# A change to a kernel

A Trainium2 kernel in raw Bass. Each change is traced through the code before it is run; then its result is given, and at the end why.

## The inputs

From the reference program:

~~~python
D_MODEL = 1024
BATCH = 1
SEQ = 512
DEPTH = 2
D_MIX = D_MODEL
W_CONV = D_MIX // 4
W_GLA = D_MIX // 4
W_MLA = D_MIX // 4
W_CFM = D_MIX // 4
SC_WIDTH = 3
GLA_HEADS = 4
GLA_DV = W_GLA // GLA_HEADS
GLA_DK = GLA_DV // 2
GLA_LOWRANK = 16
GLA_TAU = 16.0
GLA_CHUNK = 64
MLA_HEADS = 4
MLA_V_DIM = W_MLA // MLA_HEADS
MLA_NOPE = 64
MLA_ROPE = 32
MLA_Q_RANK = 256
MLA_KV_RANK = 128
ROPE_BASE = 10000.0
Q_BLOCK = 128
CFM_WIDTH = 31
D_FF = 2816
FFN_CONV_WIDTH = 3
DN_ALPHA = (2.0 * DEPTH) ** 0.25
DN_BETA = (8.0 * DEPTH) ** -0.25
EPS = 1e-5
SPLIT_SIZES = (
    W_CONV, W_CONV, W_CONV,
    GLA_HEADS * GLA_DK, GLA_HEADS * GLA_DK, W_GLA, W_GLA,
    GLA_LOWRANK, GLA_LOWRANK,
    MLA_Q_RANK, MLA_KV_RANK, MLA_ROPE,
    2 * W_CFM,
)
D_IN = sum(SPLIT_SIZES)
DEPTH_2 = 1
CTX_LEN = 256
GRID_W = 64
MIX_W = 2 * D_MODEL
SSD_HEADDIM = 64
SSD_W = 3 * MIX_W // 4
SSD_HEADS = SSD_W // SSD_HEADDIM
SSD_GROUPS = 4
SSD_HPG = SSD_HEADS // SSD_GROUPS
SSD_STATE = 128
def setup_inputs(seed=0):
    out = dict(first_inputs(seed))
    for name, value in second_inputs(seed + 1).items():
        if name != "x":
            out[name + "_2"] = value
    return out
def setup_inputs(seed=0):
    import zlib
    import numpy as np
    out = dict(_drawn_inputs(seed))
    spreads = {}
    factors = {'b_gla_a': 8.0,
     'g_gla_head': 6.704,
     'g_mla_q': 6.305,
     'g_mla_kv': 4.272,
     'g_cfm_ln': 5.17,
     'b_cfm_ln': 4.92,
     'g_branch': 3.417,
     'ctx_2': 7.158,
     'c_ctx_2': 8.0,
     'b_mod_2': 2.88,
     'norm1_w_2': 5.312,
     'norm2_w_2': 3.384,
     'conv_b_2': 21.996,
     'd_skip_2': 35.232,
     'ssd_norm_w_2': 6.205,
     'pool_scale_2': 2.799,
     'router_b_2': 6.975,
     'b1_2': 24.877,
     'b2_2': 64.0,
     'final_norm_w_2': 8.148}
    for name, (base, spread) in spreads.items():
        noise = np.random.default_rng([zlib.crc32(name.encode()), seed]).standard_normal(out[name].shape)
        drawn = base * np.exp(spread * noise) if base else spread * noise
        out[name] = jnp.asarray(drawn.astype(out[name].dtype))
    for name, factor in factors.items():
        out[name] = (out[name] * factor).astype(out[name].dtype)
    return out
~~~

## The kernel

This version passes the check below. Parts that the changes do not touch are left out, as marked.

~~~python
from contextlib import ExitStack
import numpy as np
import concourse.bass as bass
from concourse import mybir
P = 128
T = 512
TB = T // P
D = 1024
KD = D // P
DEPTH = 2
D_FF = 2816
KF = D_FF // P
HEADS = 4
DK = 32
DV = 64
NOPE = 64
ROPE = 32
# ... lines 18 to 30 left out
GROUPS = 4
# ... lines 32 to 34 left out
SSD_W = SSD_HEADS * HEAD_W
GW = HPG * HEAD_W
XC = SSD_W // P
# ... lines 38 to 55 left out
TILE = 1024
TWO_PI = 2.0 * np.pi
WORK = 26016
# ... lines 59 to 74 left out
def offsets(spec, start=0):
    out, at = {}, start
# ... lines 77 to 86 left out
PROJ = ["a0", "a1", "gate0", "gate1", "misc", "ckv", "cq0", "cq1", "q", "k",
        "b0", "b1", "c0", "c1", "h0", "h1", "gg0", "gg1"]
SLOT = {n: i for i, n in enumerate(PROJ)}
# ... lines 90 to 93 left out
class Count:
# ... lines 95 to 98 left out
    def up(self, *names):
        self.n += 1
        for name in names:
            self.note(*name)
        return 1
    def all_but(self, last):
        return max(self.n - last, 0)
    def close(self):
        self.found[("per_turn", self.key)] = (self.key, self.n)
def build(nc, io, marks, found):
    with ExitStack() as ctx:
# ... lines 110 to 113 left out
        pe_done, act_done, dve_done = sem("pe_done"), sem("act_done"), sem("dve_done")
# ... lines 115 to 145 left out
        sq = sb("sq", [P, KD, T])
# ... lines 147 to 150 left out
        rstd = sb("rstd", [P, 2, T])
# ... lines 152 to 157 left out
        work = sb("work", [P, WORK])
        def const(name):
            a, n = CONST_AT[name]
            return consts[:, a:a + n]
        def col(l, name, i=0):
            a = COMMON_AT[name][0] if l is None else at_ + l * LAYER_N + LAYER_AT[name][0]
            return cols[:, a + i:a + i + 1]
# ... lines 165 to 170 left out
        place = [0]
# ... lines 172 to 177 left out
        def parts(name, n, t):
            region(n * t)
            return nc.alloc_sbuf_tensor_at(name, [P, n, t], F32R, offset=work_at + 4 * (place[0] - n * t))
        proj = rows(len(PROJ))
        vtok = rows(TB, MIX)
        mixer_start = place[0]
        kc = rows(HEADS)
        qc = rows(HEADS)
# ... lines 186 to 190 left out
        turned_at = place[0]
        turned = rows(2)
        place[0] = turned_at
        qdiag = region(2 * HEADS * T).rearrange("p (d j n) -> p d j n", d=2, j=TB)
        kdec = work[:, mixer_start + 10 * T:mixer_start + 14 * T].rearrange("p (d i s) -> p d i s", d=2, i=NSUB)
        amat23 = work[:, mixer_start + 14 * T:mixer_start + 22 * T].rearrange("p (h j t) -> p h j t", h=2, j=TB)
        place[0] = mixer_start
        dtmp = rows(2)
        khat = region(4 * P).rearrange("p (d r s) -> p d r s", d=2, r=2)
        qhat = region(4 * T).rearrange("p (d r t) -> p d r t", d=2, r=2)
# ... lines 201 to 206 stand in the diff
        ubuf = rows(4, T + 2)
        cbuf = rows(4)
        gbuf = rows(2)
        h_hi, h_lo = parts("h_hi", KD, T), parts("h_lo", KD, T)
# ... lines 211 to 215 left out
        place[0] = 0
        xtok = rows(TB, SSD_W)
        btok = rows(TB, GROUPS * P)
        y_start = place[0]
        xctx = rows(CB, SSD_W)
        bctx = rows(CB, GROUPS * P)
        place[0] = y_start
        ytok = rows(TB, SSD_W)
        states = rows(2, SSD_W)
        xw_at = place[0]
        xw, xs = region(SSD_W), region(SSD_W)
        seg_at = place[0]
# ... lines 228 to 255 left out
        place[0] = 0
# ... lines 257 to 299 left out
        def when(*name):
            return marks[name][1] if marks is not None else 1
        def reached(*name):
            return (sems[marks[name][0]], marks[name][1]) if marks is not None else (pe_done, 1)
# ... lines 304 to 315 left out
        def _(sp):
# ... lines 317 to 330 left out
            def load(e, t, signal, count):
                if t < 2 * KD:
                    src = io["w1"][bass.ds(e * KD + t % KD, 1)].rearrange("a p n -> p (a n)")
                    src = src[:, t // KD * TILE:(t // KD + 1) * TILE]
                else:
                    src = io["w2"][bass.ds(e * KD + t - 2 * KD, 1)].rearrange("a p n -> p (a n)")
                sp.wait_ge(signal, count)
                sp.dma_start(ring[:, t % RING, :], src).then_inc(s_tile[t % RING], 16)
# ... lines 339 to 358 left out
            sp.wait_ge(dve_done, when("normed", ("final",), KD - 1))
# ... lines 360 to 362 left out
        def _(pool):
# ... lines 364 to 368 left out
            for l in range(DEPTH):
                pool.wait_ge(dve_done, when("query", l, HEADS - 1))
                nc.gpsimd.memset(qdiag, 0.0).then_inc(pool_done, did.up(("qdiag_zero", l)))
                pool.wait_ge(act_done, when("exps", l, HEADS * TB - 1))
                nc.gpsimd.memset(kdec[:, 0], 0.0).then_inc(pool_done, did.up(("kdec_zero", l, 0)))
                pool.wait_ge(pe_done, when("full", "turn", l, HEADS * TB - 1))
# ... lines 375 to 377 left out
            pool.wait_ge(act_done, when("norm_out", ("ln2", DEPTH - 1), KD - 1))
# ... lines 379 to 384 left out
            for half in range(2):
                for at, name, n in ((0, "b1", 2 * D), (2 * D, "b2", D)):
                    pool.dma_start(biases_raw[half * 32:half * 32 + 32, at:at + n], io[name]).then_inc(s_bias, 16)
# ... lines 388 to 393 left out
            for half in range(2):
                r = slice(half * 32, half * 32 + 32)
                nc.gpsimd.tensor_copy(two_idents[r, :], const("ident")[r, r]).then_inc(pool_done, did.up())
# ... lines 397 to 469 left out
        def _(pe):
# ... lines 471 to 473 left out
            def bank(*name):
                b = state["job"] % 8
                state["job"] += 1
                if holder[b] is not None:
                    pe.wait_ge(*reached("free", *holder[b]))
                holder[b] = name
                found[("bank",) + name] = ("bank", b)
                return banks[b]
            def mm(out, l, r, start, stop, *full):
                ins = nc.tensor.matmul(out, l, r, start=start, stop=stop)
                if full:
                    ins.then_inc(pe_done, did.up(("full",) + full))
                elif state["pending"]:
                    ins.then_inc(s_used, state["pending"])
                    state["pending"] = 0
# ... lines 489 to 494 left out
            def tile():
                if state["stream"] == MOD_AT:
                    state["stream"] += 6 * KD
                state["stream"] += 1
                return loaded(state["stream"] - 1)
            def modulation(part):
                out = bank("mod", part)
                first, n = MOD_PARTS[part]
                assert state["mod"] == first
                pe.wait_ge(act_done, when("csil"))
                for m in range(n):
                    w = loaded(MOD_AT + first + m).rearrange("p (k m) -> p k m", m=P)
                    for k in range(KD):
                        mm(out[:, 2 * m:2 * m + 2], w[:, k, :], csil[:, 2 * k:2 * k + 2], k == 0, k == KD - 1,
                           *(("mod", part) if (m, k) == (n - 1, KD - 1) else ()))
                    used()
                state["mod"] += n
            def used(n=1):
                state["pending"] += n
            def chunks(name, lhs, rhs, n, m=P, width=T, ready=None):
                out = bank(*name)
                for k in range(n):
                    if ready:
                        pe.wait_ge(*reached(*ready, k))
                    mm(out[0:m, 0:width], lhs(k), rhs(k), k == 0, k == n - 1, *(name if k == n - 1 else ()))
            def norm(tag, src, at, n, ones, center=True, width=T):
                if center and tag[0] in ("in", "cfm"):
                    pe.wait_ge(dve_done, when("norm_in", tag))
                    chunks(("mean", tag), lambda k: ones, lambda k: src[:, k, :], n)
                if ("mean", tag) in MOD_PARTS:
                    modulation(("mean", tag))
                chunks(("var", tag), lambda k: ones, lambda k: squares(width)[:, at + k, :], n, width=width,
                       ready=("square", tag))
                if ("var", tag) in MOD_PARTS:
                    modulation(("var", tag))
            def running(kind, tag, src, k, ready):
                if k == 0:
                    state[kind] = bank(kind, tag)
                pe.wait_ge(*reached(*ready, k))
# ... lines 534 to 553 left out
            ident, ones, ones_mix, ones_d = const("ident"), const("ones"), const("ones_mix"), const("ones_d")
            norm(("in",), xT, 0, KD, ones_d)
            for l in range(DEPTH):
# ... lines 557 to 568 left out
                pe.wait_ge(dve_done, when("normed", ("kv", l), 0))
# ... lines 570 to 574 left out
                pe.wait_ge(dve_done, when("normed", ("q", l), 1))
# ... lines 576 to 582 left out
                def scores(i):
                    pe.wait_ge(dve_done, when("query", l, i // TB))
                    chunks(("score", l, i), lambda k: qc[0:96, i // TB, i % TB * P:(i % TB + 1) * P],
                           lambda k: kc[0:96, i // TB, :], 1)
                def values(name, vals, probs_of, h):
                    o = DV * (h % 2)
                    out = bank(*name)
                    for s in range(TB):
                        mm(out[o:o + DV, :], vals[:, s, h * DV:(h + 1) * DV], probs_of(s), s == 0, s == TB - 1,
# ... lines 592 to 594 left out
                pe.wait_ge(act_done, when("key_nope", l, HEADS - 1))
                pe.wait_ge(act_done, when("mv_kept", l, TB - 1))
                scores(0)
                for i in range(HEADS * TB):
                    if i + 1 < HEADS * TB:
# ... lines 600 to 603 left out
                    out = bank("turn", l, i)
                    for s in range(TB):
                        ins = nc.tensor.transpose(out[:, s * P:(s + 1) * P], probs[:, i % 2, s * P:(s + 1) * P], ident)
                    ins.then_inc(pe_done, did.up(("full", "turn", l, i)))
                    if i % TB == TB - 1:
                        h = i // TB
# ... lines 610 to 615 stand in the diff
                        out = bank("gdiag", l, j, d)
# ... lines 617 to 622 stand in the diff
                    for h in range(HEADS):
                        out = bank("goff", l, j, h)
                        hp = slice(DK * h, DK * (h + 1))
                        if j > 0:
                            mm(out[:, 0:j * P], khat[hp, 1, j % 2, :], qhat[hp, 1, j % 2, 0:j * P], True, True,
                               *(("goff", l, j, h) if j == TB - 1 else ()))
                        if j < TB - 1:
                            mm(out[:, (j + 1) * P:T], khat[hp, 0, j % 2, :], qhat[hp, 0, j % 2, (j + 1) * P:T],
# ... lines 631 to 633 left out
                    if j == 1:
                        modulation(("gla", l))
                    if j >= 2:
                        project(l, ("gg0", "gg1")[j - 2])
# ... lines 638 to 654 stand in the diff
                running("mean", ("ln1", l), xT, KD - 1, ("norm_in", ("ln1", l)))
                norm(("ln1", l), xT, 0, KD, ones_d)
                first = state["stream"]
                def split_tile(t):
# ... lines 659 to 663 left out
                def three(out, hi, lo, x_hi, x_lo, at, k, start, stop, *full):
                    w = slice(at * P, (at + 1) * P)
                    mm(out[:], hi[:, w], x_hi[:, k, :], start, False)
                    mm(out[:], lo[:, w], x_hi[:, k, :], False, False)
                    mm(out[:], hi[:, w], x_lo[:, k, :], False, stop, *full)
                def first_pair():
                    (hi0, lo0), (hi1, lo1) = split_tile(0), split_tile(1)
                    outs = [bank("up", l, 0, v) for v in range(2)]
                    for v, hi in enumerate((hi0, hi1)):
                        for k in range(KD):
                            if v == 0:
                                pe.wait_ge(act_done, when("h_hi", l, k))
                            mm(outs[v][:], hi[:, k * P:(k + 1) * P], h_hi[:, k, :], k == 0, False)
                    for v, lo in enumerate((lo0, lo1)):
# ... lines 678 to 688 left out
                def up(t, c, v):
                    hi, lo = split_tile(t)
                    pe.wait_ge(dve_done, when("w_lo", l, t))
                    out = bank("up", l, c, v)
                    for k in range(KD):
                        three(out, hi, lo, h_hi, h_lo, k, k, k == 0, k == KD - 1,
                              *(("up", l, c, v) if k == KD - 1 else ()))
                    did.note("split_used", l, t)
                    used()
# ... lines 698 to 739 left out
            chunks(("dt_of", "x"), lambda k: w[:, k, 0:DT_W], lambda k: xT[:, k, :], KD, DT_W,
                   ready=("norm_out", ("x1",)))
            chunks(("dt_of", "c"), lambda k: w[:, k, 0:DT_W], lambda k: hc[:, k, :], KD, DT_W, CTX,
                   ready=("norm_out", ("ctx1",)))
# ... lines 744 to 787 left out
            for s, (d, kind, b) in enumerate(SCAN):
# ... lines 789 to 823 left out
                for g in range(GROUPS):
                    src = (btok if kind == "x" else bctx)[:, b, g * P:(g + 1) * P]
# ... lines 826 to 856 left out
            chunks(("router",), lambda k: w[:, k, 0:EXPERTS], lambda k: xT[:, k, :], KD, EXPERTS,
                   ready=("norm_out", ("x2",)))
# ... lines 859 to 978 left out
            for m in range(KD):
                out = bank("sums", m)
                for b in range(TB):
                    ins = nc.tensor.transpose(out[:, b * P:(b + 1) * P], h2[:, b, m * P:(m + 1) * P], ident)
                ins.then_inc(pe_done, did.up(("full", "sums", m)))
            norm(("final",), None, 0, KD, ones_d, center=False)
        @block.scalar
# ... lines 986 to 996 stand in the diff
                    scale=scale).then_inc(act_done, did.up(("free", "var", tag), ("deviation", tag)))
            def layer_norm(tag, src, n):
                act.wait_ge(act_done, did.n)
                for k in range(n):
                    act.wait_ge(dve_done, when("centred", tag, k))
                    nc.scalar.activation(sq[:, k, :], src[:, k, :], ACT.Square).then_inc(act_done, did.up(("square",
                        tag, k)))
                deviation(tag)
            def shifted(tag, src, dst, n, bcol, func=ACT.Identity):
                act.wait_ge(act_done, did.n)
                for k in range(n):
                    act.wait_ge(dve_done, when("normed", tag, k))
                    nc.scalar.activation(dst[:, k, :], src[:, k, :], func, bias=bcol(k)).then_inc(act_done,
                        did.up(("norm_out", tag, k)))
            act.wait_ge(s_in, 16 * 5)
            nc.scalar.activation(csil[:], col2("cond", 0, 16), ACT.Silu).then_inc(act_done, did.up(("csil",)))
            layer_norm(("in",), xT, KD)
            shifted(("in",), xT, hT, KD, lambda k: col(None, "ln_in_b", k))
# ... lines 1015 to 1019 left out
            for l in range(DEPTH):
                def keep(name, func=ACT.Copy, **kw):
                    act.wait_ge(pe_done, when("full", "proj", l, name))
                    act.wait_ge(act_done, did.n)
                    nc.scalar.activation(proj[:, SLOT[name], :], bank_of("proj", l, name)[:], func,
                        **kw).then_inc(act_done, did.up(("free", "proj", l, name), ("proj", l, name)))
                for i, name in enumerate(("ckv", "cq0", "cq1")):
                    tag, k = (("kv", l), 0) if i == 0 else (("q", l), i - 1)
                    act.wait_ge(pe_done, when("full", "proj", l, name))
                    act.wait_ge(act_done, did.n)
                    nc.scalar.activation(sq[:, i, :], bank_of("proj", l, name)[:], ACT.Square).then_inc(act_done,
# ... lines 1031 to 1047 left out
                scale = (NOPE + ROPE) ** -0.5
                def turned_out(i):
# ... lines 1050 to 1055 left out
                    if b == TB - 1:
                        o = DV * (h % 2)
                        act.wait_ge(pe_done, when("full", "yc", l, h))
                        act.wait_ge(act_done, did.n)
                        nc.scalar.activation(y[o:o + DV, 4 + h // 2, :], bank_of("yc", l, h)[o:o + DV, :],
                            ACT.Copy).then_inc(act_done, did.up(("free", "yc", l, h), ("yc", l, h)))
# ... lines 1062 to 1068 left out
                for i in range(HEADS * TB):
# ... lines 1070 to 1073 left out
                    nc.scalar.activation(score[:, i % 2, :], bank_of("score", l, i)[:], ACT.Copy,
                        scale=scale).then_inc(act_done, did.up(("free", "score", l, i), ("score_kept", l, i)))
# ... lines 1076 to 1083 left out
                    if i == DECAY_STEP + 1:
                        for d in range(2):
                            act.wait_ge(dve_done, when("la_abs", l, d))
                            nc.scalar.activation(e_la[:, d, :], e_la[:, d, :], ACT.Exp, scale=-1.0).then_inc(act_done,
                                did.up())
                        for d in range(2):
                            act.wait_ge(act_done, did.all_but(1))
# ... lines 1091 to 1097 left out
                turned_out(HEADS * TB - 1)
                for j in range(TB):
                    for d in range(2):
# ... lines 1101 to 1104 left out
                        for i in range(NSUB):
# ... lines 1106 to 1108 left out
                            nc.scalar.activation(kdec[:, d, i, s0:s1], cpos[:, d, j * P + s0:j * P + s1], ACT.Exp,
                                bias=cpos[:, d, a:a + 1], scale=-1.0).then_inc(act_done, did.up(*([("kdec_exp", l, j,
                                d)] if i == NSUB - 1 else [])))
                    for d in range(2):
                        if 0 < (TB - 1 - j, j)[d]:
                            a = (j * P + P - 1, j * P)[d]
                            t0, t1 = (((j + 1) * P, T), (0, j * P))[d]
                            if j >= 2:
                                act.wait_ge(pe_done, when("full", "goff", l, j - 2, HEADS - 1))
                            act.wait_ge(act_done, did.n)
                            nc.scalar.activation(khat[:, d, j % 2, :], cpos[:, d, j * P:(j + 1) * P], ACT.Exp,
                                bias=cpos[:, d, a:a + 1], scale=-1.0).then_inc(act_done, did.up())
                            act.wait_ge(act_done, did.n)
                            nc.scalar.activation(qhat[:, d, j % 2, t0:t1], cpos[:, d, t0:t1], ACT.Exp, bias=cneg[:,
# ... lines 1123 to 1128 stand in the diff
                        if j > 0:
                            act.wait_ge(act_done, did.n)
                            nc.scalar.activation(amat(h)[:, j, 0:j * P], src[:, 0:j * P],
                                ACT.Copy).then_inc(act_done, did.up(*([("free", "goff", l, j,
                                h)] if j == TB - 1 else [])))
                        if j < TB - 1:
# ... lines 1135 to 1142 stand in the diff
                    src = bank_of("yb", l, h)
# ... lines 1144 to 1169 stand in the diff
                    act.wait_ge(s_tile[n % RING], 16 * (n // RING + 1))
                    act.wait_ge(pe_done, when("split_used", l, t - NSPLIT) if t >= NSPLIT else when("full", "var", ("ln1", l)))
                    nc.scalar.activation(split_hi[t % NSPLIT], ring[:, n % RING, :], ACT.Copy).then_inc(act_done,
                        did.up(("w_hi", l, t)))
                for t in range(NSPLIT):
                    round_tile_ff(t)
                for k in range(KD):
                    act.wait_ge(dve_done, when("normed", ("ln1", l), k))
                    nc.scalar.activation(h_hi[:, k, :], xT[:, k, :], ACT.Identity, bias=col(l, "ln1_b", k)).then_inc(
                        act_done, did.up(("h_hi", l, k)))
                shifted(("ln1", l), xT, hT, KD, lambda k: col(l, "ln1_b", k))
                def gated(c):
# ... lines 1182 to 1185 left out
                    nc.scalar.activation(gbuf[:, c % 2, :], cbuf[:, 2 * c % 4, :], ACT.Silu).then_inc(act_done,
# ... lines 1187 to 1192 left out
                for t, (kind, c, v) in enumerate(FFN_SEQ):
                    if 1 <= t < len(FFN_SEQ) - 2:
                        round_tile_ff(t + 2)
                    if l == DEPTH - 1 and (kind, c) == ("down", FFN_PARTS - 1):
                        if v == CTX_VAR - 1:
                            act.wait_ge(s_ctx, 16)
                            act.wait_ge(dve_done, when("free", "down", l, 0, KD - 1))
                            for k in range(KD):
                                nc.scalar.activation(squares(CTX)[:, k, :], hc[:, k, :], ACT.Square).then_inc(act_done,
# ... lines 1202 to 1223 left out
            for k in range(KD):
                act.wait_ge(dve_done, when("normed", ("ln2", DEPTH - 1), k))
                nc.scalar.activation(hT[:, k, :], xT[:, k, :], ACT.Identity, bias=col(DEPTH - 1, "ln2_b", k)).then_inc(
                    act_done, did.up(("norm_out", ("ln2", DEPTH - 1), k)))
                if k < KD // 2:
                    act.wait_ge(act_done, did.n)
                    nc.scalar.activation(sq[:, k, :], hT[:, k, :], ACT.Square).then_inc(act_done,
# ... lines 1231 to 1238 left out
            def convolved_x(c):
                dst = conv_x[:, c % 2] if c < XC else (b_t[:, c - XC] if c < XC + GROUPS else c_t[:, c - XC - GROUPS])
                act.wait_ge(dve_done, when("conv", "x", c))
                act.wait_ge(act_done, did.n)
                nc.scalar.activation(dst, conv_x[:, c % 2], ACT.Silu, bias=col2("conv_b", c)).then_inc(act_done,
# ... lines 1244 to 1249 left out
            def to_tokens(c):
                for kind, n, xd, bd in (("x", TB, xtok, btok), ("c", CB, xctx, bctx)):
                    dst, o = (xd, c * P) if c < XC else (bd, (c - XC) * P)
# ... lines 1253 to 1276 left out
            nc.scalar.activation(dt[:], dt[:], ACT.Exp, scale=-1.0).then_inc(act_done, did.up())
            act.wait_ge(act_done, did.n)
            nc.scalar.activation(dt[:], dt[:], ACT.Ln, bias=const("ones")[:, 0:1]).then_inc(act_done,
# ... lines 1280 to 1326 left out
            for i in range(Z_BESIDE):
                act.wait_ge(act_done, did.n)
                nc.scalar.activation(hT[:, i, :], hT[:, i, :], ACT.Silu).then_inc(act_done, did.up(("z_silu", i)))
# ... lines 1330 to 1340 left out
            for i in range(Z_BESIDE, SSD_W // 512 * TB):
# ... lines 1342 to 1344 left out
                nc.scalar.activation(zs[:, i % 2, :], bank_of("z", *divmod(i, TB))[:], ACT.Silu).then_inc(act_done,
# ... lines 1346 to 1350 left out
            nc.scalar.activation(rs_tok[:], sumsq[:], ACT.Sqrt, bias=const("eps2"),
                scale=1.0 / SSD_W).then_inc(act_done, did.up(("tok_dev",)))
# ... lines 1353 to 1365 left out
            for k in range(KD):
                act.wait_ge(dve_done, when("mixer_out", k))
                nc.scalar.activation(sq[:, k, :], hT[:, k, :], ACT.Square).then_inc(act_done, did.up(("square",
# ... lines 1369 to 1389 left out
            act.wait_ge(dve_done, when("normed_all", ("x2",)))
# ... lines 1391 to 1401 left out
            def expert_block(i, more):
                turn_did = Count("act", found, ("moe" if more else "moe_last",))
                def sigmoid(half):
                    act.wait_ge(moe_dve_done, in_turn(i, "g_part", half, more=more))
                    nc.scalar.activation(sig, g_part, ACT.Sigmoid, scale=SWIGLU_ALPHA).then_inc(moe_act_done,
# ... lines 1407 to 1437 left out
                for n in range(2):
                    nc.scalar.activation(y_slot[:, n * 512:(n + 1) * 512], banks[4 + n], ACT.Copy,
                        scale=gate_cur).then_inc(moe_act_done, turn_did.up(("y_kept", n)))
# ... lines 1441 to 1446 left out
            for k in range(KD):
                act.wait_ge(dve_done, when("summed", k))
                nc.scalar.activation(sq[:, k, :], hT[:, k, :], ACT.Square).then_inc(act_done, did.up(("square",
                    ("final",), k)))
            deviation(("final",), "eps2")
        @block.vector
        def _(dve):
            did = Count("dve", found)
            norms = []
            def modulated(part):
                first, n = MOD_PARTS[part]
                dve.wait_ge(pe_done, when("full", "mod", part))
                nc.vector.tensor_tensor(modv[:, first:first + n, :],
# ... lines 1460 to 1468 stand in the diff
                return out
            def centre(tag, src, n):
                dve.wait_ge(pe_done, when("full", "mean", tag))
                mean = bank_of("mean", tag)
                dve.wait_ge(dve_done, did.n)
# ... lines 1474 to 1483 stand in the diff
                        tag)] if k == n - 1 else [])))
                if ("var", tag) in MOD_PARTS:
                    modulated(("var", tag))
            def rms_scaled(tag, dst, src, gain, width=T):
                inv = inverse(tag, width)
                for k in range(KD):
                    nc.vector.scalar_tensor_tensor(out=dst[:, k, :], in0=src[:, k, :], scalar=gain(k), in1=inv,
                        op0=ALU.mult, op1=ALU.mult).then_inc(dve_done, did.up(("normed", tag, k), *([("normed_all",
                        tag)] if k == KD - 1 else [])))
            def conv(dst, padded, taps, w):
                n = len(dst)
                for j in taps:
                    for c in range(n):
                        a, b = padded(c)[:, j:j + T], w(c, j)
                        if j == 0:
                            dve.wait_ge(dve_done, did.n)
                            nc.vector.tensor_scalar(dst[c], a, b, None, ALU.mult).then_inc(dve_done, did.up())
                        else:
                            dve.wait_ge(dve_done, did.all_but(n - 1))
                            nc.vector.scalar_tensor_tensor(out=dst[c], in0=a, scalar=b, in1=dst[c], op0=ALU.mult,
# ... lines 1504 to 1515 left out
            nc.vector.tensor_scalar(ang, ang, const("inv_freq")[q, :], None, ALU.mult).then_inc(dve_done, did.up())
# ... lines 1517 to 1548 left out
            for l in range(DEPTH):
                dve.wait_ge(s_zero, 16)
                dve.wait_ge(s_put, 16)
                dve.wait_ge(act_done, when("proj", l, "misc"))
# ... lines 1553 to 1567 left out
                for h in range(HEADS):
                    dve.wait_ge(pe_done, when("full", "qh", l, h))
                    src = bank_of("qh", l, h)
                    dve.wait_ge(dve_done, did.n)
                    nc.vector.tensor_tensor(turned[q, 0, :], src[q, :], cos_t[q, :], ALU.mult).then_inc(dve_done,
                        did.up())
                    nc.vector.tensor_copy(qc[0:NOPE, h, :], src[0:NOPE, :]).then_inc(dve_done, did.up(("free", "qh",
# ... lines 1575 to 1588 left out
                for c in range(2):
                    dve.wait_ge(act_done, when("proj", l, f"gate{c}"))
                    dve.wait_ge(dve_done, did.n)
                    nc.vector.tensor_tensor(padc[:, c, 15:T + 15], proj[:, SLOT["a0"] + c, :], proj[:,
                        SLOT["gate0"] + c, :], ALU.mult).then_inc(dve_done, did.up())
# ... lines 1594 to 1600 left out
                def decay(piece):
# ... lines 1602 to 1630 left out
                    if 9 <= piece < 13:
                        h = piece - 9
                        dve.wait_ge(pool_done, when("qdiag_zero", l))
                        for d in range(2):
# ... lines 1635 to 1637 left out
                            nc.vector.tensor_tensor(out, z_la[hp, d, :].rearrange("p (n s) -> p n s", s=SUB), proj[hp,
                                SLOT["q"], :].rearrange("p (n s) -> p n s", s=SUB), ALU.mult).then_inc(dve_done,
                                did.up())
                for i in range(HEADS * TB):
# ... lines 1642 to 1647 left out
                    if i == PADS_STEP:
                        for c in range(2):
                            dve.wait_ge(act_done, when("proj", l, f"c{c}"))
                            dve.wait_ge(act_done, when("proj", l, f"h{c}"))
                            dve.wait_ge(dve_done, did.n)
                            nc.vector.tensor_tensor(pads[:, c, 1:T + 1], proj[:, SLOT["c0"] + c, :],
                                proj[:, SLOT["h0"] + c, :], ALU.mult).then_inc(dve_done, did.up())
# ... lines 1655 to 1665 left out
                dve.wait_ge(act_done, when("proj", l, "b1"))
                for c in range(2):
                    dve.wait_ge(dve_done, did.n)
                    nc.vector.tensor_tensor(y[:, c, :], y[:, c, :], proj[:, SLOT["b0"] + c, :],
                        ALU.mult).then_inc(dve_done, did.up(("ya", l)))
                for j in range(TB):
                    kj = proj[:, SLOT["k"], j * P:(j + 1) * P]
# ... lines 1673 to 1678 left out
                    for d in range(2):
                        if 0 < (TB - 1 - j, j)[d]:
# ... lines 1681 to 1683 left out
                            nc.vector.tensor_tensor(khat[:, d, j % 2, :], khat[:, d, j % 2, :], kj,
                                ALU.mult).then_inc(dve_done, did.up())
                            dve.wait_ge(dve_done, did.n)
                            nc.vector.tensor_tensor(qhat[:, d, j % 2, t0:t1], qhat[:, d, j % 2, t0:t1], proj[:,
# ... lines 1688 to 1693 stand in the diff
                        m = mask.rearrange("p (i t) -> p i t", t=SUB).unsqueeze(1).to_broadcast([P, HEADS, NSUB, SUB])
                        dve.wait_ge(dve_done, did.n)
                        nc.vector.tensor_tensor(dtmp[:, d].rearrange("p (h i t) -> p h i t", h=HEADS, t=SUB), src, m,
                            ALU.mult).then_inc(dve_done, did.up(("free", "gdiag", l, j, d)))
                    dve.wait_ge(dve_done, did.n)
                    for g, am in enumerate((amat01, amat23)):
                        dve.wait_ge(dve_done, did.n)
                        nc.vector.tensor_tensor(am[:, :, j, j * P:(j + 1) * P], dtmp[:, 0,
                            g * MIX:(g + 1) * MIX].rearrange("p (h t) -> p h t", h=2), dtmp[:, 1,
                            g * MIX:(g + 1) * MIX].rearrange("p (h t) -> p h t", h=2), ALU.add).then_inc(dve_done,
                            did.up())
# ... lines 1705 to 1710 stand in the diff
                    nc.vector.scalar_tensor_tensor(out=o, in0=o, scalar=col(l, "gla_head_g", c), in1=inverse(("gla",
                        l, c)), op0=ALU.mult, op1=ALU.mult).then_inc(dve_done, did.up(("normed_all", ("gla", l, c))))
                    dve.wait_ge(dve_done, did.n)
# ... lines 1714 to 1726 stand in the diff
                    nc.vector.scalar_tensor_tensor(out=xT[:, m, :], in0=hT[:, m, :], scalar=ALPHA, in1=bank_of("mix",
                        l, m)[:], op0=ALU.mult, op1=ALU.add).then_inc(dve_done, did.up(("free", "mix", l, m),
                        ("norm_in", ("ln1", l), m)))
                dve.wait_ge(dve_done, did.n)
                centre(("ln1", l), xT, KD)
                scaled(("ln1", l), xT, xT, KD, lambda k: col(l, "ln1_g", k))
                dve.wait_ge(pe_done, when("full", "mix", l, KD - 1))
# ... lines 1734 to 1742 left out
                for k in range(KD):
                    dve.wait_ge(act_done, when("h_hi", l, k))
                    nc.vector.scalar_tensor_tensor(out=h_lo[:, k, :], in0=xT[:, k, :], scalar=col(l, "ln1_b", k),
# ... lines 1746 to 1776 left out
                for t, (kind, a, b) in enumerate(FFN_SEQ):
# ... lines 1778 to 1803 left out
                    if a == 0:
                        dve.wait_ge(act_done, when("norm_out", ("ln1", l), b))
# ... lines 1806 to 1814 left out
            for k in range(KD // 2, KD):
                dve.wait_ge(act_done, when("norm_out", ("ln2", DEPTH - 1), k))
                nc.vector.tensor_tensor(sq[:, k, :], hT[:, k, :], hT[:, k, :], ALU.mult).then_inc(dve_done,
# ... lines 1818 to 1872 left out
            for s, (d, kind, b) in enumerate(SCAN):
# ... lines 1874 to 1944 left out
                for g in range(GROUPS):
                    st = states[:, d, g * GW:(g + 1) * GW]
                    dve.wait_ge(pe_done, when("full", "st", s, g))
                    src = bank_of("st", s, g)[:, 0:GW]
                    if first:
                        dve.wait_ge(dve_done, did.n)
                        nc.vector.tensor_copy(st, src).then_inc(dve_done, did.up(("free", "st", s, g), ("state", s)))
                    else:
                        dve.wait_ge(dve_done, did.n)
                        nc.vector.tensor_tensor(st, st, src, ALU.add).then_inc(dve_done, did.up(("free", "st", s, g),
# ... lines 1955 to 2056 left out
            src = bank_of("rank")
# ... lines 2058 to 2193 left out
MOD_PARTS = {}
FFN_PARTS = -(-KF // 8)
FFN_SEQ = []
for _p in range(FFN_PARTS):
# ... lines 2198 to 2208 stand in the diff
        MOD_PARTS[part] = (first, n)
        first += n
    assert first == 6 * KD, first
_mod_parts()
# ... lines 2213 to 2221 left out
def _parts():
    out, left = [], TWO_PI
    for bits in (10, 11, 24):
# ... lines 2225 to 2227 left out
        out.append(float(part))
# ... lines 2229 to 2240 left out
    full = -(-k // 8) * 8
# ... lines 2242 to 2246 left out
def layer_tiles(inp, l):
    w = inp["w_in"][l]
    zeros = lambda n: np.zeros((D, n), w.dtype)
    cut, at = {}, 0
# ... lines 2251 to 2264 left out
    up = np.zeros((P, 512), w.dtype)
# ... lines 2266 to 2272 left out
def constants():
# ... lines 2274 to 2280 left out
    inv = f(10000.0) ** (-np.arange(0, ROPE, 2, dtype=f) / f(ROPE))
# ... lines 2282 to 2320 left out
def kernel(**inputs):
# ... lines 2322 to 2324 left out
    def program(marks):
        nc = _bacc.Bacc("TRN2", target_bir_lowering=False, num_devices=1)
        io = {n: nc.dram_tensor(f"in_{n}", a.shape, mybir.dt.from_np(a.dtype), kind="ExternalInput").ap()
              for n, a in arrays.items()}
        io["out"] = nc.dram_tensor("out_h", (P, KD * T), F32, kind="ExternalOutput").ap()
# ... lines 2330 to 2336 left out
~~~

## The check

Each version is built for the chip and then run in the instruction-level simulator with its race detector on. The run must end, and the outputs must be finite and agree with the reference within bounds. A version can fail by a data race, a semaphore race, a deadlock, NaN or inf, wrong values, a read of memory that it has not written, or a refusal by the build. The simulator fills memory that was never written with NaN and refuses most reads of bytes that still belong to an earlier tile.

## Change 1, to the kernel above

~~~diff
--- before.py
+++ after.py
@@ -201,6 +201,9 @@
         amat01 = sq[:].rearrange("p (h j) t -> p h j t", h=2)
         spare = lambda name: proj[:, SLOT[name]:SLOT[name] + 2, :]
         z_la, cneg, e_la, cpos = sq[:, 6:8, :], spare("misc"), spare("cq0"), spare("gate0")
+        assert place[0] <= mixer_start + 7 * T
+        deviations = work[:, mixer_start + 7 * T:mixer_start + 10 * T].rearrange("p (c t) -> p c t", t=T)
+        early_squares = {"cfm": spare("cq0"), 0: spare("c0"), 2: spare("h0"), 3: spare("c0")}
         yn = proj[:, 0:KD, :]
         place[0] = 0
         act_hi_ff, act_lo_ff = parts("act_hi_ff", ACT_SLOTS, T), parts("act_lo_ff", ACT_SLOTS, T)
@@ -610,6 +613,10 @@
                         pe.wait_ge(act_done, when("turned", l, i))
                         values(("yc", l, h), vmla, lambda s: probs_t[:, h % 2, s, :], h)
                 token_values(l, 0)
+                pe.wait_ge(dve_done, when("norm_in", ("cfm", l)))
+                chunks(("mean", ("cfm", l)), lambda k: ones_mix, lambda k: proj[:, k, :], 2)
+                def variance(tag, rows_of):
+                    chunks(("var", tag), lambda k: ones_mix, lambda k: rows_of[:, k, :], 2, ready=("square", tag))
                 for j in range(TB):
                     for d in range(2):
                         pe.wait_ge(dve_done, when("kdec", l, j, d))
@@ -617,6 +624,10 @@
                         for i in range(NSUB):
                             mm(out[:, i * 64:(i + 1) * 64], kdec[:, d, i, :], qdiag[:, d, j, i * 64:(i + 1) * 64],
                                True, True, *(("gdiag", l, j, d) if i == NSUB - 1 else ()))
+                    if j == TB - 1:
+                        variance(("cfm", l), early_squares["cfm"])
+                        for b in (0, 2):
+                            variance(("branch", l, b), early_squares[b])
                     for d in range(2):
                         if 0 < (TB - 1 - j, j)[d]:
                             pe.wait_ge(dve_done, when("qhat", l, j, d))
@@ -638,17 +649,27 @@
                 pe.wait_ge(dve_done, when("amat", l))
                 for h in range(HEADS):
                     values(("yb", l, h), vtok, lambda s: amat(h)[:, s, :], h)
-                for c in range(2):
-                    norm(("gla", l, c), sq, c, 1, const("heads64"), center=False)
-                modulation(("cfm", l))
-                norm(("cfm", l), proj, 0, 2, ones_mix)
-                for b in range(4):
-                    norm(("branch", l, b), sq, 2 * b, 2, ones_mix, center=False)
-                for b in range(4):
+                    if h >= 2:
+                        norm(("gla", l, h - 2), sq, h - 2, 1, const("heads64"), center=False)
+                def mix_part(w, out, m, ks):
+                    for k in ks:
+                        mm(out[:], w[:, k, :], yn[:, k, :], k == 0, k == 3, *(("mix", l, m) if k == 3 else ()))
+                opened = [(tile().rearrange("p (k m) -> p k m", m=P), bank("mix", l, m)) for m in range(MIX_OPEN)]
+                for b in (0, 2, 3):
                     pe.wait_ge(dve_done, when("normed", ("branch", l, b), 1))
+                    for m, (w, out) in enumerate(opened):
+                        mix_part(w, out, m, (2 * b, 2 * b + 1))
+                    if b == 0:
+                        variance(("branch", l, 3), early_squares[3])
+                    if b == 2:
+                        variance(("branch", l, 1), sq[:, 2:4, :])
+                pe.wait_ge(dve_done, when("normed", ("branch", l, 1), 1))
                 for m in range(KD):
-                    w = tile().rearrange("p (k m) -> p k m", m=P)
-                    chunks(("mix", l, m), lambda k: w[:, k, :], lambda k: yn[:, k, :], KD)
+                    if m < MIX_OPEN:
+                        mix_part(*opened[m], m, (2, 3))
+                    else:
+                        w = tile().rearrange("p (k m) -> p k m", m=P)
+                        mix_part(w, bank("mix", l, m), m, (0, 1, 4, 5, 6, 7, 2, 3))
                     used()
                     if m > 0:
                         running("mean", ("ln1", l), xT, m - 1, ("norm_in", ("ln1", l)))
@@ -986,11 +1007,12 @@
         def _(act):
             did = Count("act", found)
             norms = []
-            def deviation(tag, eps="eps", width=T, scale=1.0):
-                if len(norms) >= 2:
-                    act.wait_ge(dve_done, when("normed_all", norms[-2]))
-                out = rstd[:, len(norms) % 2, 0:width]
-                norms.append(tag)
+            def deviation(tag, eps="eps", width=T, scale=1.0, out=None):
+                if out is None:
+                    if len(norms) >= 2:
+                        act.wait_ge(dve_done, when("normed_all", norms[-2]))
+                    out = rstd[:, len(norms) % 2, 0:width]
+                    norms.append(tag)
                 act.wait_ge(pe_done, when("full", "var", tag))
                 act.wait_ge(act_done, did.n)
                 nc.scalar.activation(out, bank_of("var", tag)[:, 0:width], ACT.Sqrt, bias=const(eps),
@@ -1123,6 +1145,9 @@
                                 d, a:a + 1]).then_inc(act_done, did.up(("qhat_exp", l, j, d)))
                     if j < 2:
                         keep_values(2 * j)
+                    if j == TB - 1:
+                        for i, tag in enumerate((("cfm", l), ("branch", l, 0), ("branch", l, 2))):
+                            deviation(tag, out=deviations[:, i, :])
                     for h in range(HEADS):
                         act.wait_ge(pe_done, when("full", "goff", l, j, h))
                         src = bank_of("goff", l, j, h)
@@ -1135,8 +1160,18 @@
                             act.wait_ge(act_done, did.n)
                             nc.scalar.activation(amat(h)[:, j, (j + 1) * P:T], src[:, (j + 1) * P:T],
                                 ACT.Copy).then_inc(act_done, did.up(("free", "goff", l, j, h)))
+                    if j == TB - 2:
+                        keep("gg0")
                 did.note("amat_off", l)
-                keep("gg0", ACT.Silu), keep("gg1", ACT.Silu)
+                nc.scalar.activation(proj[:, SLOT["gg0"], :], proj[:, SLOT["gg0"], :], ACT.Silu).then_inc(act_done,
+                    did.up(("gate_gg0", l)))
+                keep("gg1", ACT.Silu)
+                shifted(("cfm", l), proj, y[:, 6:8, :], 2, lambda k: col(l, "cfm_b", k), ACT.Silu)
+                def squared(tag, src, dst):
+                    for k in range(2):
+                        act.wait_ge(act_done, did.n)
+                        nc.scalar.activation(dst[:, k, :], src[:, k, :], ACT.Square).then_inc(act_done,
+                            did.up(("square", tag, k)))
                 for h in range(HEADS):
                     o = DV * (h % 2)
                     act.wait_ge(pe_done, when("full", "yb", l, h))
@@ -1144,26 +1179,20 @@
                     act.wait_ge(act_done, did.n)
                     nc.scalar.activation(proj[o:o + DV, SLOT["b0"] + h // 2, :], src[o:o + DV, :],
                         ACT.Copy).then_inc(act_done, did.up(("free", "yb", l, h)))
-                act.wait_ge(act_done, did.n)
-                for c in range(2):
-                    act.wait_ge(act_done, did.n)
-                    nc.scalar.activation(sq[:, c, :], proj[:, SLOT["b0"] + c, :], ACT.Square).then_inc(act_done,
-                        did.up(("square", ("gla", l, c), 0)))
+                    if h % 2:
+                        c = h // 2
+                        act.wait_ge(act_done, did.n)
+                        nc.scalar.activation(sq[:, c, :], proj[:, SLOT["b0"] + c, :], ACT.Square).then_inc(act_done,
+                            did.up(("square", ("gla", l, c), 0)))
+                        if c == 0:
+                            act.wait_ge(pe_done, when("full", "var", ("branch", l, 0)))
+                            squared(("branch", l, 3), y[:, 6:8, :], early_squares[3])
                 for c in range(2):
                     deviation(("gla", l, c))
-                layer_norm(("cfm", l), proj, 2)
-                shifted(("cfm", l), proj, y[:, 6:8, :], 2, lambda k: col(l, "cfm_b", k), ACT.Silu)
-                for b, ready in enumerate((("ya", l), ("yb_gated", l), None, None)):
-                    if ready:
-                        act.wait_ge(dve_done, when(*ready))
-                    else:
-                        act.wait_ge(act_done, did.n)
-                    for k in range(2):
-                        act.wait_ge(act_done, did.n)
-                        nc.scalar.activation(sq[:, 2 * b + k, :], y[:, 2 * b + k, :], ACT.Square).then_inc(act_done,
-                            did.up(("square", ("branch", l, b), k)))
-                for b in range(4):
-                    deviation(("branch", l, b))
+                deviation(("branch", l, 3))
+                act.wait_ge(dve_done, when("yb_gated", l))
+                squared(("branch", l, 1), y[:, 2:4, :], sq[:, 2:4, :])
+                deviation(("branch", l, 1))
                 layer_norm(("ln1", l), xT, KD)
                 def round_tile_ff(t):
                     n = when("split", l, t)
@@ -1460,9 +1489,10 @@
                     bank_of("mod", part)[:, 0:2 * n].rearrange("p (m c) -> p m c", c=2),
                     col2("b_mod", first, n).unsqueeze(2).to_broadcast([P, n, 2]), ALU.add).then_inc(dve_done,
                     did.up(("free", "mod", part)))
-            def inverse(tag, width=T):
-                out = rstd[:, len(norms) % 2, 0:width]
-                norms.append(tag)
+            def inverse(tag, width=T, out=None):
+                if out is None:
+                    out = rstd[:, len(norms) % 2, 0:width]
+                    norms.append(tag)
                 dve.wait_ge(act_done, when("deviation", tag))
                 nc.vector.reciprocal(out, out).then_inc(dve_done, did.up())
                 dve.wait_ge(dve_done, did.n)
@@ -1474,10 +1504,10 @@
                 for k in range(n):
                     nc.vector.tensor_tensor(src[:, k, :], src[:, k, :], mean[:], ALU.subtract).then_inc(dve_done,
                         did.up(("centred", tag, k), *([("free", "mean", tag)] if k == n - 1 else [])))
-            def scaled(tag, dst, src, n, gcol):
+            def scaled(tag, dst, src, n, gcol, at=None):
                 if ("mean", tag) in MOD_PARTS:
                     modulated(("mean", tag))
-                inv = inverse(tag)
+                inv = inverse(tag, out=at)
                 for k in range(n):
                     nc.vector.scalar_tensor_tensor(out=dst[:, k, :], in0=src[:, k, :], scalar=gcol(k), in1=inv,
                         op0=ALU.mult, op1=ALU.mult).then_inc(dve_done, did.up(("normed", tag, k), *([("normed_all",
@@ -1688,6 +1718,18 @@
                                 SLOT["q"], t0:t1], ALU.mult).then_inc(dve_done, did.up(("qhat", l, j, d)))
                     if j == 2:
                         modulated(("gla", l))
+                    if j == 0:
+                        centre(("cfm", l), proj, 2)
+                    if j in (1, 2):
+                        dve.wait_ge(act_done, when("yc", l, HEADS - 1))
+                        for tag, src, dst in (((("cfm", l), proj[:, 0:2, :], early_squares["cfm"]),
+                                               (("branch", l, 0), y[:, 0:2, :], early_squares[0])) if j == 1 else
+                                              ((("branch", l, 2), y[:, 4:6, :], early_squares[2]),)):
+                            for k in range(2):
+                                dve.wait_ge(dve_done, did.all_but(1))
+                                nc.vector.tensor_tensor(dst[:, k, :], src[:, k, :], src[:, k, :], ALU.mult).then_inc(
+                                    dve_done, did.up(("square", tag, k)))
+                        dve.wait_ge(dve_done, did.n)
                     for d, mask in enumerate((const("upto"), const("after"))):
                         dve.wait_ge(pe_done, when("full", "gdiag", l, j, d))
                         src = bank_of("gdiag", l, j, d)[:].rearrange("p (i h t) -> p h i t", h=HEADS, t=SUB)
@@ -1705,6 +1747,13 @@
                     dve.wait_ge(dve_done, did.n)
                 dve.wait_ge(act_done, when("amat_off", l))
                 nc.vector.memset(negmax[:, 0:1], 0.0).then_inc(dve_done, did.up(("amat", l)))
+                def branch(b, at=None):
+                    dve.wait_ge(dve_done, did.n)
+                    scaled(("branch", l, b), yn[:, 2 * b:2 * b + 2, :], y[:, 2 * b:2 * b + 2, :], 2,
+                           lambda k: col(l, "branch_g", 2 * b + k), at)
+                scaled(("cfm", l), proj, proj, 2, lambda k: col(l, "cfm_g", k), deviations[:, 0, :])
+                dve.wait_ge(act_done, when("norm_out", ("cfm", l), 1))
+                branch(0, deviations[:, 1, :])
                 for c in range(2):
                     o = proj[:, SLOT["b0"] + c, :]
                     dve.wait_ge(dve_done, did.n)
@@ -1714,13 +1763,9 @@
                     dve.wait_ge(dve_done, did.n)
                     nc.vector.tensor_tensor(y[:, 2 + c, :], o, proj[:, SLOT["gg0"] + c, :],
                         ALU.mult).then_inc(dve_done, did.up(("yb_gated", l)))
-                centre(("cfm", l), proj, 2)
-                modulated(("cfm", l))
-                scaled(("cfm", l), proj, proj, 2, lambda k: col(l, "cfm_g", k))
-                dve.wait_ge(act_done, when("norm_out", ("cfm", l), 1))
-                for b in range(4):
-                    scaled(("branch", l, b), yn[:, 2 * b:2 * b + 2, :], y[:, 2 * b:2 * b + 2, :], 2,
-                           lambda k: col(l, "branch_g", 2 * b + k))
+                branch(2, deviations[:, 2, :])
+                branch(3)
+                branch(1)
                 for m in range(KD):
                     dve.wait_ge(pe_done, when("full", "mix", l, m))
                     dve.wait_ge(dve_done, did.n)
@@ -2198,11 +2243,12 @@
     _cs = range(8 * _p + (_p > 0), min(8 * _p + 9, KF))
     FFN_SEQ += [("up", _c, _v) for _c in _cs for _v in range(2)]
     FFN_SEQ += [("down", _p, _m) for _m in range(KD)]
-MOD_BEHIND = tuple(range(6, 60, 6))
+MOD_BEHIND = tuple(range(2, 56, 3))
+MIX_OPEN = 6
 def _mod_parts():
     spots = []
     for l in range(DEPTH):
-        spots += [(("gla", l), 2), (("cfm", l), 3), (("var", ("cfm", l)), 2), (("var", ("branch", l, 3)), 4)]
+        spots += [(("gla", l), 2)]
         spots += [(("var", ("ln1", l)), 2)] + [(("ff", l, t), 1) for t in MOD_BEHIND] + [(("var", ("ln2", l)), 2)]
     first = 0
     for part, n in spots:
~~~

### Trace

1. The hunks in order.
- Names: `deviations` (work, mixer_start+7T to +10T) and `early_squares` (proj slots cq0/cq1, c0/c1, h0/h1).
- PE: the cfm mean moves before the j loop. Three variances go in at j=3, the gla variances among the `yb` values, and six mix banks stay open with K order 0,1,4,5,6,7,2,3.
- ACT: `deviation(out=)`, three deviations at j=3, `keep("gg0")` at j=2, in-place Silu, shifted cfm earlier, squares reordered.
- DVE: `inverse(out=)`, centre at j=0, squares at j=1 and 2, branches in order 0,2,3,1.
- Modulation: `MOD_BEHIND` has new values, and the cfm and branch parts are dropped.

2. Modulation count. `range(2, 56, 3)` is 2,5,...,53, 18 values. Per layer 2+2+18+2 = 24, and twice that is 48 = `6 * KD`. Before: 2+3+2+4+2+9+2 = 24. FFN_SEQ has 44 up and 24 down entries, 68 in all, so t=53 exists. PE order gla, var ln1, ff, var ln2 keeps `state["mod"] == first`. The explicit `modulated(("cfm", l))` goes with its part, and the "var" cases are guarded by `in MOD_PARTS`. The code that handles ff parts is left out.

3. Region of `deviations`. dtmp takes 2T, khat 4P = T, qhat 4T, so place is exactly mixer_start+7T and the assert holds. kdec begins at 10T. Does 7T to 10T hold live data? qc covers 4T to 8T and is last read by score 15. The names at 8T to 10T are in left-out lines. If they belong to attention, as their place after qc suggests, their last PE reads precede the j loop, and ACT writes only after `when("full", "var", tag)` at j=3, a later PE instruction. No printed line contradicts that.

4. `early_squares`. spare("cq0") is also e_la. DVE writes it at j=1 after `when("yc", l, HEADS - 1)`, which ACT signals in `turned_out(15)`, after its printed decay work on e_la. The j-loop exponentials read cpos and cneg, not e_la. c0 and h0 were read by DVE for `pads` in the earlier loop. Branch 3 reuses c0/c1 after ACT waits on `("full", "var", ("branch", l, 0))`, so PE has finished reading. Sources: y[0:2] comes from DVE, followed by waits on did.n, and y[4:6] from ACT, covered by yc. The centred proj rows 0:2 come from j=0, and the `did.n` waits in its mask section cover them, so `all_but(1)` suffices at j=1.

5. The `yn` writes. Branch 0 writes slots 0,1 after `norm_out` cfm 1, so ACT has finished reading. Branch 2 writes misc/ckv (cneg) and branch 1 writes the gate slots (cpos); ACT's reads end before `amat_off`, which DVE awaited. Branch 3 writes cq0/cq1; the cfm variance read was complete before its deviation. These are safe.

6. amat01 is all eight sq rows. ACT writes sq[0] after h=1, having waited for full yb 1. PE has then read both amat(0) and amat(1), and amat(2), amat(3) lie in amat23. sq[1] is written after h=3 and sq[2:4] after `yb_gated`. All land on dead rows.

7. Bank rotation. Call gdiag (2,0) job 0. Then gdiag (2,1) is 1, goff 2-5, gg0 6, gdiag j=3 7-8, variances cfm/0/2 9-11, goff 12-15, gg1 16.
- Job 9 needs 1 freed by the DVE masks. Jobs 10-13 need goff 2-5 freed by ACT at j=2. Job 14 needs gg0 (6).
- Before, `keep("gg0")` ran after the loop, so goff h=2 would wait on ACT, which waits on goff. The new `if j == TB - 2: keep("gg0")` frees job 6 at j=2.
- yb0 17 needs the cfm variance (9), yb1 18, yb2 19; gla0 20, yb3 21, gla1 22; these need 10-14, all freed by ACT.
- mix 0-5 are 23-28. Job 28 needs gla0 (20), freed by `deviation(("gla", l, 0))`, which needs no mix. Job 27 needs yb2.
- var branch 3 is 29 (needs yb3), var branch 1 is 30 (needs gla1). The running mean at m=1 is 31 and needs mix 0 (23), completed at m=0 and freed by DVE. mix 6 is 32 and needs mix 1. No bank cycle.
- At j=0, the cfm mean bank is freed by `centre` before the DVE masks, with no dependence on later banks.

8. Cross-engine cycle in the tail? PE needs normed branch 0: DVE scales cfm, ACT's `shifted` gives norm_out, DVE runs branch 0. ACT then copies yb0 and yb1, squares gla 0 and branch 3, and goes on to yb2 and yb3. PE issues var branch 3 after the branch 0 products. ACT's `deviation(branch 3)` waits for that; its norms[-2] is gla 0, which DVE completes from gla deviations issued earlier. ACT then squares branch 1, PE reaches that variance after branch 2, and DVE runs 2, 3, 1 in turn. Each wait points backwards, so the question closes.

9. rstd parity. ACT appends gla0, gla1, branch 3, branch 1, ln1. DVE appends gla0, gla1, then branch 3, branch 1, ln1, while cfm, branch 0 and branch 2 pass an explicit buffer on both engines. The halves agree, and the deviations indices 0,1,2 match cfm, 0, 2.

10. gg0 Silu has no wait in front. Its producer, the j=2 keep, is followed by `act.wait_ge(act_done, did.n)` before the j=3 copies, so the value has completed. The DVE product with gg0 follows the gla inverse, whose deviation waited for all earlier ACT results.

11. Accumulation. For m<6, start is at k=0 in b=0; 4,5 then 6,7; the final (2,3) stops at k=3 with the full mark. Each group owns a bank, so the Trainium skill's rule that `first_mm` clears the whole bank harms none of the others. For m≥6 the order also begins at 0 and ends at 3. Every branch normed wait precedes its products.

12. Weight ring. Six mix tiles are taken before any `used()`. The value of RING and the body of `loaded` are left out; fewer than six slots would hang. `used()` still follows each m in tile order, and the increment rides on a later matmul of the in-order stream, so release is not premature. Nothing printed decides the ring size.

13. Operands. The new DVE products have both inputs and output in SBUF on 128 partitions; activations and matmuls keep old forms. No new allocation occurs.

14. The riskiest new accesses are the squares in cq0/cq1 and the six open banks. The yc wait closes the first, and the gla deviations close the second. The ring depth and the left-out tenants of 8T to 10T remain unseen. No fault follows from the printed lines, so the forecast is a pass.

Verdict before the run: it passes the check (chance of passing: 77 in 100).

### Result

The version passed the check. It also gave the right result on a Trainium2 chip.

## Why change 1 passed

A near version deadlocked:

~~~text
DeadlockException: Deadlock detected!
simulate(): machine quiescent with 20 timeline(s) still parked — deadlock:
  Core 0: ACT waits for PE, PE waits for ACT.
  The program has branches, so an instruction said to be still to come may never run.
  Core 0: ACT is stuck at I-10371 (EventSemaphore, just before kernel.py:1156): pe_done (Sem100) is 107 and must be >= 108. PE I-2117 (Matmult, kernel.py:486) wou
~~~

From that version to this one:

~~~diff
--- before.py
+++ after.py
@@ -1161,6 +1161,10 @@
                             nc.scalar.activation(amat(h)[:, j, (j + 1) * P:T], src[:, (j + 1) * P:T],
                                 ACT.Copy).then_inc(act_done, did.up(("free", "goff", l, j, h)))
+                    if j == TB - 2:
+                        keep("gg0")
                 did.note("amat_off", l)
-                keep("gg0", ACT.Silu), keep("gg1", ACT.Silu)
+                nc.scalar.activation(proj[:, SLOT["gg0"], :], proj[:, SLOT["gg0"], :], ACT.Silu).then_inc(act_done,
+                    did.up(("gate_gg0", l)))
+                keep("gg1", ACT.Silu)
                 shifted(("cfm", l), proj, y[:, 6:8, :], 2, lambda k: col(l, "cfm_b", k), ACT.Silu)
                 def squared(tag, src, dst):
~~~

The riskiest place is the rotation of eight PSUM banks, `b = state["job"] % 8`, where `bank` waits for the last holder's `free` mark. Count gdiag (2,0) as job 0. Then gg0 is job 6, the three variances added before the `goff` loop at j=3 are jobs 9 to 11, and `goff` takes jobs 12 to 15. Job 14, head 2, reuses the bank of gg0. ACT must therefore free gg0 before it waits for that head's `goff`. The lines `if j == TB - 2:` and `keep("gg0")` do so, and the Silu stays for later, in place.

In the near version `keep("gg0", ACT.Silu)` stood after the j loop. PE waited for the gg0 bank to be freed, and ACT waited for `when("full", "goff", l, j, h)`, which PE had yet to issue. The message names this pair: ACT wants `pe_done` 108 and has 107, just before the copy that follows the `goff` wait, and the missing increment belongs to a matmul issued through `mm`. Head 2 at j=3 is likely; the message does not name it. Without the three variances `goff` would take jobs 9 to 12 and yb0 job 14, after the loop, so the late `keep` did no harm. The rule comes from the code, and the message bears it out.

The trace in hindsight. Step 7 decided it: it gave gg0 job 6 and `goff` head 2 job 14, and named the cycle that the near version's run shows. Step 3 (the tenants of 8T to 10T) and step 12 (the depth of the weight ring) rested on left-out lines, as did the meaning of `amat(h)` in step 6. The simulator pass settles that six tiles held before the first `used()` do not hang there and that no race on those rows was detected. On the chip, the correct result shows only that the run there ended and came out right.

To carry over. When bank requests are added to a rotation whose slots wait for their last holder, renumber the jobs and check that each reused bank is freed before its consumer engine waits for work behind that request.
